# A change to a kernel

A Trainium2 kernel in raw Bass. Each change is traced through the code before it is run; then its result is given, and at the end why.

## The inputs

From the reference program:

~~~python
D_MODEL = 1024
BATCH = 1
SEQ = 1024
DEPTH = 1
DEC_BATCH = 8
DEC_SEQ = 4
PAST_LEN = 4096
PAGE_SIZE = 128
C_CONV = D_MODEL
CONV_WIDTH = 31
N_HEADS = 8
QK_NOPE = 128
QK_ROPE = 64
V_DIM = 128
Q_LORA = 384
KV_LORA = 256
ROPE_THETA = 10000.0
Q_BLOCK = 128
ATTN_SCALE = (QK_NOPE + QK_ROPE) ** -0.5
D_FF = 2816
FFN_CONV_WIDTH = 3
DN_ALPHA = (2.0 * DEPTH) ** 0.25
DN_BETA = (8.0 * DEPTH) ** -0.25
LN_EPS = 1e-5
RMS_EPS = 1e-6
SPLIT_Q = 2 * C_CONV
SPLIT_KV = SPLIT_Q + Q_LORA
SPLIT_KR = SPLIT_KV + KV_LORA
SPLIT_GATE = SPLIT_KR + QK_ROPE
IN_WIDTH = SPLIT_GATE + 2 * D_MODEL
POOL_NUM, POOL_DEN = 5, 4
kernel_name = 'hybrid_conformer_mla_convffn_deepnorm_step'
~~~

The reference program's inputs, by name, type and shape:

~~~text
x_prompt: float32 [1, 1024, 1024]
x_sample: float32 [8, 4, 1024]
cache_kv_latent: float32 [1, 320, 128, 256]
cache_k_rope: float32 [1, 320, 128, 64]
state_conv: float32 [1, 8, 30, 1024]
state_ffn_conv: float32 [1, 8, 2, 5632]
page_table: int32 [8, 32]
w_in: float32 [1, 1024, 4800]
b_in: float32 [1, 4800]
conv_dw_w: float32 [1, 31, 1024]
conv_dw_b: float32 [1, 1024]
conv_ln_g: float32 [1, 1024]
conv_ln_b: float32 [1, 1024]
w_conv_out: float32 [1, 1024, 1024]
q_norm_g: float32 [1, 384]
w_uq: float32 [1, 384, 1536]
kv_norm_g: float32 [1, 256]
w_uk: float32 [1, 256, 8, 128]
w_uv: float32 [1, 256, 8, 128]
w_mla_out: float32 [1, 1024, 1024]
w_mix_out: float32 [1, 1024, 1024]
ln1_g: float32 [1, 1024]
ln1_b: float32 [1, 1024]
w_up: float32 [1, 1024, 5632]
ffn_dw_w: float32 [1, 3, 5632]
ffn_dw_b: float32 [1, 5632]
w_down: float32 [1, 2816, 1024]
ln2_g: float32 [1, 1024]
ln2_b: float32 [1, 1024]
~~~

## The kernel

This version passes the check below. Parts that the changes do not touch are left out, as marked.

~~~python
from contextlib import ExitStack
import numpy as np
import concourse.bass as bass
from concourse import mybir
F32 = mybir.dt.float32
F32R = mybir.dt.float32r
BF16 = mybir.dt.bfloat16
I32 = mybir.dt.int32
ALU = mybir.AluOpType
ACT = mybir.ActivationFunctionType
AX = mybir.AxisListType
P = 128
D = 1024
S = 1024
NB, NT = 8, 4
NS = NB * NT
T = S + NS
CW = 31
FW = 3
H = 8
DN, DR, DV = 128, 64, 128
QL, KL = 384, 256
PAST, PAGE = 4096, 128
# ... lines 24 to 32 left out
NEG = -1.0e30
MT = D // P
CH = T // 3
KT = D // P
FT = F // P
HALO = CW - 1
KEEP = HALO + NS
V_A, V_GL, V_Q, V_KV, V_KR = 0, 8, 16, 19, 21
V_GA, V_GB, V_CB, V_LG, V_LB, V_QG, V_KG, V_FB = 22, 30, 38, 46, 54, 62, 65, 67
# ... lines 42 to 44 left out
def program(nc, A, O):
    ctx = ExitStack()
    with ctx:
        base0 = (nc.sbuf_base + 63) // 64 * 64
        top = nc.sbuf_usable_end
        def at(name, shape, dt, off):
            size = int(np.prod(shape[1:])) * (2 if dt == BF16 else 4)
            assert base0 + off + size <= top, (name, base0 + off + size, top)
            return nc.alloc_sbuf_tensor_at(name, shape, dt, offset=base0 + off)
        def sem(name):
            return ctx.enter_context(nc.semaphore(name))
        ident = at("ident", [P, P], F32, 0)
        maskc = at("maskc", [P, P], F32, 512)
        ones = at("ones", [P, P], F32, 1024)
# ... lines 59 to 64 left out
        RAW, HL = 2, 4
        R0 = 4480
        wraw = at("wraw", [P, RAW, D], F32, R0)
# ... lines 68 to 73 stand in the diff
        u = at("u", [P, MT, T], F32, R1 + 2 * XB)
        sl = at("sl", [P, MT, T], F32R, R1 + 2 * XB)
        sh = at("sh", [P, MT, T], F32R, R1 + 3 * XB)
        Y = R1 + 3 * XB
# ... lines 78 to 84 left out
        Z = R1 + 4 * XB
# ... lines 86 to 95 left out
        psx = [ctx.enter_context(nc.psum_tensor(f"ps{n}", [P, 3, 512], F32)) for n in "ab"]
        pst = ctx.enter_context(nc.psum_tensor("pst", [P, 2, 512], F32))
# ... lines 98 to 116 left out
        rk = at("rk", [P, T], F32, X0 + 63360)
# ... lines 118 to 120 left out
        U0 = X0 + 2 * XB
# ... lines 122 to 130 left out
        knh = at("knh", [P, S], F32R, U0 + 50176)
        knl = at("knl", [P, S], F32R, U0 + 54272)
        vh = at("vh", [P, 8, P], F32R, U0 + 58368)
        vl = at("vl", [P, 8, P], F32R, U0 + 62464)
        pbuf = [at(f"pbuf{j}", [P, S], F32, Z + 16896 + j * 4096) for j in range(2)]
# ... lines 136 to 170 stand in the diff
        mgl = at("mgl", [P, MT, T], F32R, X0 + 3 * XB)
        mt = (stat, s1)
        res = at("res", [P, MT, T], F32, X0)
        frows = at("frows", [NB * (FW - 1), 2 * F], F32, X0 + XB)
        pfx = at("pfx", [P, 2 * FT, NB, FW - 1], F32, Z + 25344)
# ... lines 176 to 250 left out
        pv_done = sem("pv_done")
        o_read = sem("pv_read")
        smp_in = sem("sample_tables_in")
        idx_done = sem("page_rows_known")
# ... lines 255 to 280 stand in the diff
        vl_done = sem("v_lo_done")
        gm_in = [sem(f"gate_b_and_merged_a_in{j}") for j in range(2)]
# ... lines 283 to 314 left out
        y_b = sem("ln2_bias_done")
        y_out = [sem(f"y_out{j}") for j in range(4)]
# ... lines 317 to 328 stand in the diff
            ring[name] = (j, uses[j])
            uses[j] += 1
        U1A = list(uses)
        uses = [uses[0] + 2 * MT, uses[1] + 2 * MT]
        for k, name in enumerate(("kv0", "kv1", "mean", "kr", "q0", "var", "q1", "q2", "ya0", "ya1",
# ... lines 334 to 367 left out
        w_in_v = A["w_in"].rearrange("l (k p) c -> p (l k) c", p=P)
        w_co_v = A["w_conv_out"].rearrange("l (k p) c -> p (l k) c", p=P)
        def slot3(t, n):
            return t[:, n % t.shape[1], :].rearrange("p (k c) -> p k c", c=P)
        def split(x):
# ... lines 373 to 378 stand in the diff
            for t in range(4):
                sp.dma_start(xrow[t][:, :], A["x_prompt"][0, t * P:(t + 1) * P, :]).then_inc(x_in[t], 16)
                if t == 0:
                    sp.dma_start(ident[:, :], A["c_ident"]).then_inc(c_in, 16)
            for t in range(4, 9):
                sp.wait_ge(x_hi, t - 3)
                if t < 8:
                    sp.dma_start(xrow[t % 4][:, :], A["x_prompt"][0, t * P:(t + 1) * P, :]).then_inc(x_in[t % 4], 16)
                else:
                    sp.dma_start(xrow[0][0:NS, :], A["x_sample"].rearrange("b t c -> (b t) c")).then_inc(x_in[0], 16)
            sp.dma_start(maskc[:, :], A["c_mask"]).then_inc(c2_in, 16)
            def load(n, src):
                sp.wait_ge(lo_done, n + 1)
                sp.dma_start(slot3(wraw, n % RAW), src).then_inc(raw_in[n % RAW], 16)
# ... lines 393 to 437 left out
            with sp.Fori(0, H) as h:
                sp.wait_ge(lo_done, 2 * h + (N2 + 1))
                s0, s1_ = slot3(wraw, N2), slot3(wraw, N2 + 1)
                sp.dma_start(s0[:, 0:3, :], uq[:, :, bass.ds(h * HQ, DN)]).then_inc(raw_in[0], 16)
                for c, w, f in kr_parts:
                    sp.dma_start(s0[:, 3:6, c:c + w], uq[:, :, bass.ds(h * HQ + (DN + f), w)]).then_inc(hq_in, 16)
                sp.dma_start(s0[:, 6:8, :], uk[:, :, bass.ds(h * DN, DN)]).then_inc(hq_in, 16)
                sp.wait_ge(lo_done, 2 * h + (N2 + 2))
                sp.dma_start(s1_[:, 0:2, :], uv[:, :, bass.ds(h * DV, DV)]).then_inc(raw_in[1], 16)
# ... lines 447 to 449 left out
            def w_next(n):
# ... lines 451 to 454 left out
                else:
                    c = ((n - N5) // 2) * P + ((n - N5) % 2) * F
                    load(n, w_up_v[:, :, c:c + P])
            def merge_in(m):
                sp.dma_start(tmp[m % 2][:, :], gb_d[m]).then_inc(gm_in[m % 2], 16)
# ... lines 460 to 466 stand in the diff
                sp.wait_ge(stg_out[j], 16 * (MT + 4))
            merge_in(0)
            merge_in(1)
            for m in range(MT):
                w_next(N3 + m + 2)
# ... lines 472 to 476 left out
            sp.dma_start(frows[:, :], A["state_ffn_conv"][0].rearrange("b t c -> (b t) c")).then_inc(fr_in, 16)
# ... lines 478 to 483 left out
            def ffn_load(g, kind):
                n, ns = blk(g, kind)
                sp.wait_ge(lo_done, n + 1)
                if kind in (DOWN0, DOWN1):
                    cols = slice(0, D // 2) if kind == DOWN0 else slice(D // 2, D)
                    rows_ = slice(FT - 2, FT) if g == "last" else bass.ds(g[0] * 4 + 2 * g[1], 2)
                    dst = wraw[:, ns % RAW, :].rearrange("p (k c) -> p k c", k=2)
# ... lines 491 to 508 left out
            for t in range(9):
                n = P if t < 8 else NS
                sp.wait_ge(y_b, t + 1)
                dst = O["y_p"][0, t * P:(t + 1) * P, :] if t < 8 else O["y_s"].rearrange("b t c -> (b t) c")
# ... lines 513 to 522 left out
        def _(act):
# ... lines 524 to 551 left out
            with act.Fori(0, MT // 2) as i:
                for s in range(2):
                    m = 2 * i + s
                    for t in range(4):
# ... lines 556 to 559 left out
                        if t == 0:
# ... lines 561 to 566 left out
                            nc.scalar.activation(split(g_ext[s][:, HALO:]), acc(0), ACT.Identity,
                                                 bias=vec[:, bass.ds(m + V_A, 1)]).then_inc(free[0], 1)
                        elif t == 1:
                            act.wait_ge(w_used, 4 * m + (HL + 2))
                            nc.scalar.activation(split(sg[s][:, :]), acc(1), ACT.Sigmoid,
                                                 bias=vec[:, bass.ds(m + V_GL, 1)]).then_inc(free[1], 1)
# ... lines 573 to 720 left out
            def act_head(h, s, more):
                for i in range(10):
                    if i < 8:
# ... lines 724 to 726 left out
                        src = psx[i % 2][:, :, :].rearrange("p b n -> p (b n)")[:, 0:n]
                        nc.scalar.activation(pbuf[i % 2][:, 0:n], src, ACT.Exp, bias=nmx[:, i:i + 1],
                                             accum_out=rs[:, i:i + 1]).then_inc(free[i % 2], 1)
# ... lines 730 to 741 left out
                    if i >= 3 and i % 2 == 1:
                        a_ = (i - 3) // 2
                        act.wait_ge(pv_done, 4 * h + (a_ + 2))
                        nc.scalar.activation(vt[:, bass.ds(h, 1), a_ * 2 * P:(a_ + 1) * 2 * P].rearrange("p o n -> p (o n)"),
                                             psx[a_ % 2][:, 2, 0:2 * P], ACT.Copy).then_inc(o_read, 1)
# ... lines 747 to 751 left out
            act.sem_inc(o_read, 2)
            act_project(0, 0)
            act_values(0, 0)
            with act.Fori(0, H // 2 - 1) as i:
                for s in range(2):
                    act_head(2 * i + s, s, True)
            act_head(H - 2, 0, True)
# ... lines 759 to 789 stand in the diff
            act.wait_ge(vs_read, 1)
            for m in range(MT):
                nc.scalar.activation(vth[:, m, :], vt[:, m, :], ACT.Copy).then_inc(vh_done, 1)
            for m in range(MT):
                hi(N3 + m + 2)
# ... lines 795 to 811 left out
            for m in range(MT):
                act.wait_ge(l1_n, m + 1)
                nc.scalar.activation(res[:, m, :], res[:, m, :], ACT.Identity, scale=vec[:, V_L1G + m:V_L1G + m + 1],
                                     bias=vec[:, V_L1B + m:V_L1B + m + 1]).then_inc(l1_x, 1)
# ... lines 816 to 831 left out
            def act_ffn(g):
                for kind in kinds(g):
# ... lines 834 to 849 left out
                    new = ue[v][:, FW - 1 + S:].rearrange("p (b t) -> p b t", t=NT)
# ... lines 851 to 882 left out
        def _(pool):
# ... lines 884 to 889 left out
            def lo(n):
                pool.wait_ge(hi_done, n + 1)
                nc.gpsimd.tensor_tensor(wlo[:, n % HL, :], wraw[:, n % RAW, :], whi[:, n % HL, :].bitcast(F32),
                                        ALU.subtract).then_inc(lo_done, 1)
            with pool.Fori(0, MT) as m:
                for t in range(4):
                    pool.wait_ge(hi_done, 4 * m + (t + 1))
                    nc.gpsimd.tensor_tensor(wlo[:, t, :], wraw[:, t % RAW, :], whi[:, t, :].bitcast(F32),
                                            ALU.subtract).then_inc(lo_done, 1)
# ... lines 899 to 902 left out
            with pool.Fori(0, H // 2) as i:
                for s in range(2):
                    for v, w in ((0, D), (1, 2 * P)):
                        n = N2 + 2 * s + v
                        pool.wait_ge(hi_done, 4 * i + (n + 1))
# ... lines 908 to 934 stand in the diff
                for kind in kinds(g):
                    n, ns = blk(g, kind)
                    pool.wait_ge(hi_done, n + 3)
                    nc.gpsimd.tensor_tensor(wlo[:, (ns + 2) % HL, :], wraw[:, (ns + 2) % RAW, :],
                                            whi[:, (ns + 2) % HL, :].bitcast(F32), ALU.subtract).then_inc(lo_done, 1)
# ... lines 940 to 944 left out
            for t in range(9):
                n = P if t < 8 else NS
                pool.wait_ge(y_g, t + 1)
                nc.gpsimd.tensor_tensor(yrow[t % 4][0:n, :], yrow[t % 4][0:n, :], b2[0:n, :], ALU.add).then_inc(y_b, 1)
        @block.vector
        def _(dve):
            nc.vector.memset(ones[:, :], 1.0).then_inc(ones_set, 1)
            nc.vector.memset(s1[:, :], 0.0)
            dve.sem_inc(free[0], 1)
            dve.sem_inc(free[1], 1)
            dve.sem_inc(conv_done, 2)
            for t in range(9):
                n = P if t < 8 else NS
                src = psx[t % 2][:, 0:2, :].rearrange("p b (k n) -> p (b k) n", n=P)[:, :, 0:n]
# ... lines 959 to 1114 left out
            def dve_head(h, s, more):
                for i in range(9):
                    if i:
# ... lines 1118 to 1122 left out
                        nc.vector.tensor_scalar(pbuf[q % 2][:, 0:n], pbuf[q % 2][:, 0:n], rr[:, q:q + 1], None,
                                                ALU.mult).then_inc(p_done, 1)
                    if i < 8:
                        dve.wait_ge(s_done, 8 * h + (i + 1))
                        src = psx[i % 2][:, :, :].rearrange("p b n -> p (b n)")[:, 0:(i + 1) * P]
                        nc.vector.reduce_max(nmx[:, i:i + 1], src, axis=AX.X, negate=True).then_inc(mx_done, 1)
# ... lines 1129 to 1141 left out
            dve.sem_inc(pt_lo, 2)
            dve.wait_ge(orow_r, 10)
# ... lines 1144 to 1151 stand in the diff
                    dve_head(2 * i + s, s, True)
            dve_head(H - 2, 0, True)
# ... lines 1154 to 1232 stand in the diff
                                        ).then_inc(vl_done, 1)
            def merged_lo(m):
                dve.wait_ge(mh_done, m + 1)
                nc.vector.tensor_tensor(mgl[:, m, :], mt[m % 2][:, :], mgh[:, m, :].bitcast(F32), ALU.subtract
                                        ).then_inc(ml_done, 1)
            for m in range(MT):
                dve.wait_ge(w_used, N3 + m + HL + 1)
# ... lines 1240 to 1246 left out
                nc.vector.tensor_tensor(mt[m % 2][:, :], mt[m % 2][:, :], stg[m % 2][:, :], ALU.add).then_inc(mg_done, 1)
# ... lines 1248 to 1283 left out
            def ffn_conv(g, kind):
# ... lines 1285 to 1288 left out
                bias = vec[:, V_FB + f:V_FB + f + 1] if g == "first" else vec[:, bass.ds(f + V_FB, 1)]
# ... lines 1290 to 1294 left out
                for part_ in range(2):
                    if part_:
                        dve.wait_ge(se_set, 2 * q + (2 if v else 1))
                    for k in range(FW):
                        h = h_s if part_ else h_p
                        src = se[v][:, :, k:k + NT] if part_ else ue[v][:, k:k + S]
# ... lines 1301 to 1386 left out
        def _(pe):
# ... lines 1388 to 1485 left out
            def mm3(out, pairs, first=True, last=True):
                steps = [(w, x) for wh, wl, xh_, xl_ in pairs for w, x in ((wh, xh_), (wh, xl_), (wl, xh_))]
# ... lines 1488 to 1566 left out
            pe.sem_inc(t_done, 3)
            pe.sem_inc(pv_done, 1)
            pe_project(0, 0)
            pe_values(0, 0)
            with pe.Fori(0, H // 2 - 1) as i:
                for s in range(2):
# ... lines 1573 to 1580 stand in the diff
                if r >= 2:
                    pe.wait_ge(ql_r, r - 1)
                for v in range(4):
                    h, k = 2 * r + v // 2, v % 2
                    last = nc.tensor.transpose(pst[:, r % 2, v * P:(v + 1) * P], wukp[:, k, h * DN:(h + 1) * DN], ident[:, :])
# ... lines 1586 to 1590 left out
            for k in range(2):
                for h in range(H):
# ... lines 1593 to 1677 stand in the diff
                                            ol[:, k, :, h * NT:(h + 1) * NT], start=k == 0, stop=k == 1)
            last.then_inc(vs_done, 1)
            for m in range(MT):
                weighed(N3 + m, f"mla{m}", vth, vtl, vl_done if m == 0 else None)
# ... lines 1682 to 1757 left out
def constants():
# ... lines 1759 to 1762 left out
    rope = np.concatenate([cos, cos, -sin, sin], 0)
    mask = np.where(np.arange(P)[None, :] > np.arange(P)[:, None], NEG, 0.0).astype(np.float32)
    new = np.full((NS, NB, H, NT), NEG, np.float32)
    for b in range(NB):
# ... lines 1767 to 1775 stand in the diff
    nc = _bacc.Bacc("TRN2", target_bir_lowering=False, num_devices=1)
    arrays, ins, outs = {}, {}, {}
# ... lines 1778 to 1788 left out
~~~

## The check

Each version is built for the chip and then run in the instruction-level simulator with its race detector on. The run must end, and the outputs must be finite and agree with the reference within bounds. A version can fail by a data race, a semaphore race, a deadlock, NaN or inf, wrong values, a read of memory that it has not written, or a refusal by the build. The simulator fills memory that was never written with NaN and refuses most reads of bytes that still belong to an earlier tile.

## Change 1, to the kernel above

~~~diff
--- before.py
+++ after.py
@@ -68,6 +68,12 @@
         whi = at("whi", [P, HL, D], F32R, R0 + 8192)
         wlo = at("wlo", [P, HL, D], F32R, R0 + 24576)
         R1 = R0 + 40960
+        N1B = 4 * MT
+        N1C = N1B + 6
+        N2 = N1C + MT
+        N3 = N2 + 2 * H
+        N4 = N3 + MT
+        N5 = N4 + MT
         XB = MT * T * 4
         xh = at("xh", [P, MT, T], F32R, R1)
         xl = at("xl", [P, MT, T], F32R, R1 + XB)
@@ -136,35 +142,39 @@
         qsn = at("qsn", [P, H, NS], F32, Z + 25088)
         qsr = at("qsr", [P, H, NS], F32, Z + 26112)
         cnr = at("cnr", [NS, KL], F32, Z + 27136)
-        mnew = at("mnew", [NS, NB, H * NT], F32, Z + 28160)
+        mnew = at("mnew", [H * NT, NB, NS], F32, Z + 28160)
         cnT = at("cnT", [P, 2, NS], F32, Z + 29184)
         krT = at("krT", [DR, NS], F32, Z + 29440)
-        idx = at("idx", [P, NB, 5], I32, Z + 29568)
+        idx = at("idx", [P, NB, 4], I32, Z + 29568)
         ptb = at("ptb", [P, NB], I32, Z + 29728)
-        part = at("part", [P, 5], F32, Z + 29760)
+        part = at("part", [P, 4], F32, Z + 29760)
         nmx = at("nmx", [P, 8], F32, Z + 29792)
         rs = at("rs", [P, 8], F32, Z + 29824)
         rr = at("rr", [P, 8], F32, Z + 29856)
         HT = H * NT
         NTL = PAST // P
         cb = [at(f"cb{j}", [P, NTL, KL], F32, X0 + j * 32768) for j in range(2)]
-        kb = [at(f"kb{j}", [P, NTL, DR], F32, Z + j * 8192) for j in range(2)]
+        A0 = U0 + XB
+        rk2 = [at(f"rk{j}", [P, 512], F32R, A0 + j * 2048) for j in range(2)]
+        px = at("px", [P, NTL, HT], F32, A0 + 4096)
+        kb = at("kb", [P, NTL, DR], F32, A0 + 8192)
+        sc = [at(f"sc{j}", [HT, PAST + NS], F32, A0 + 16384 + j * 16512) for j in range(2)]
+        qc = [at(f"qc{j}", [P, 6, P], F32R, A0 + 49408 + j * 3072) for j in range(2)]
+        qall = at("qall", [P, 3, NB, HT], F32, A0 + 55552)
+        orw = at("orw", [HT, KL], F32, Z + 29888)
+        qcf = [at(f"qcf{j}", [P, 3, HT], F32, Z + 30912 + j * 384) for j in range(2)]
+        mxc = [at(f"mxc{j}", [HT, 9], F32, Z + 31680 + j * 64) for j in range(2)]
+        nms = at("nms", [HT, 2], F32, Z + 31808)
+        rsu = at("rsu", [HT, 2], F32, Z + 31840)
+        ris = at("ris", [HT, 2], F32, Z + 31872)
+        pn = at("pn", [NS, HT], F32, Z + 31904)
+        assert N3 % HL == 2
+        cth = [whi[:, j, :].rearrange("p (k n) -> p k n", k=2) for j in range(2)]
+        ctl = [wlo[:, j, :].rearrange("p (k n) -> p k n", k=2) for j in range(2)]
         wukp = at("wukp", [P, 2, H * DN], F32, X0 + 32768)
-        wukT = at("wukT", [P, H, 2, P], F32, Z + 16384)
+        wukT = at("wukT", [P, H, 2, P], F32, A0 + 16384)
         ol = at("ol", [P, 2, NB, HT], F32, X0 + 65536)
-        ct = [at(f"ct{j}", [P, 8, P], F32, U0 + 33792 + j * 4096) for j in range(2)]
-        rt = at("rt", [P, 4, P], F32, U0 + 41984)
-        px = [at(f"px{j}", [P, NTL, HT], F32, U0 + 44032 + j * 4096) for j in range(2)]
-        wuvp = at("wuvp", [P, 2, H * DV], F32, U0 + 52224)
-        qall = at("qall", [P, 4, NB, HT], F32, U0 + 60416)
-        qcur = [at(f"qcur{j}", [P, 4, HT], F32, U0 + 64512 + j * 512) for j in range(2)]
-        m1 = at("m1", [P, HT], F32, U0 + 65536)
-        bcs = at("bcs", [P, HT], F32, U0 + 65664)
-        rs1 = at("rs1", [P, HT], F32, U0 + 65792)
-        rb = at("rb", [P, HT], F32, U0 + 65920)
-        dg = at("dg", [HT, HT], F32, U0 + 66048)
-        sn = at("sn", [NS, HT], F32, U0 + 66176)
-        mxr = at("mxr", [HT, 1], F32, U0 + 66304)
+        wuvp = at("wuvp", [P, 2, H * DV], F32, A0 + 16384)
         vth = at("vth", [P, MT, T], F32R, X0)
         vtl = at("vtl", [P, MT, T], F32R, X0 + XB)
         mgh = at("mgh", [P, MT, T], F32R, U0)
@@ -255,26 +265,29 @@
         wuk_in = sem("w_uk_in")
         wuv_in = sem("w_uv_in")
         c_in_q = [[sem(f"cache{j}_in{g}") for g in range(4)] for j in range(2)]
-        k_in = [sem(f"cache_rope{j}_in") for j in range(2)]
+        k_in = [sem(f"cache_rope_in{g}") for g in range(4)]
         ql_t = sem("w_uk_transposed")
         ql_r = sem("w_uk_read")
         ql_p = sem("q_latent_done")
         ql_c = sem("q_latent_read")
         qc_done = sem("sample_queries_set")
         ct_done = sem("cache_transposed")
-        ct_c = sem("cache_latent_read")
-        ct_k = sem("cache_rope_read")
+        kr_h = sem("cache_rope_hi_done")
+        kr_l = sem("cache_rope_lo_done")
+        ct_h = sem("cache_latent_hi_done")
+        ct_l = sem("cache_latent_lo_done")
         sc_done = sem("sample_scores_done")
-        new_done = sem("new_scores_done")
-        m1_done = sem("lane_max_done")
-        mt_done = sem("lane_max_transposed")
-        dg_done = sem("max_diagonal")
-        bc_done = sem("max_broadcast")
-        sub_done = sem("scores_shifted")
+        sc_c = sem("sample_scores_copied")
+        mx_c = sem("chunk_max_done")
+        mf_done = sem("sample_max_done")
         ex_done = sem("sample_exp_done")
-        rs_done = sem("lane_sums_done")
-        spv_done = sem("sample_pv_done")
-        ol_done = sem("sample_out_done")
+        nw_done = sem("new_scores_done")
+        nw_read = sem("new_scores_read")
+        spt_done = sem("sample_prob_transposed")
+        spt_e = sem("sample_prob_read")
+        pn_e = sem("new_prob_read")
+        spv_done = sem("sample_pv_steps")
+        or_done = sem("sample_out_scaled")
         vs_done = sem("sample_v_done")
         vs_read = sem("sample_v_read")
         vh_done = sem("v_hi_done")
@@ -317,12 +330,6 @@
         kf_t = sem("ffn_rows_transposed")
         kf_r = sem("ffn_rows_read")
         ffn_out = sem("ffn_state_out")
-        N1B = 4 * MT
-        N1C = N1B + 6
-        N2 = N1C + MT
-        N3 = N2 + 2 * H
-        N4 = N3 + MT
-        N5 = N4 + MT
         uses = [5, 4]
         ring = {}
         def take(name, j):
@@ -373,6 +380,9 @@
             return x.rearrange("p (c n) -> p c n", n=CH)
         gate_cols = (0, D, C_G + D, C_G)
         kr_parts = ((0, 64, 0), (64, 32, 32), (96, 32, 0))
+        def place(j, g):
+            return (j + g + (g >= 2)) % 2
+        W = psx[1][:, 2, :]
         block = ctx.enter_context(nc.Block())
         @block.sync
         def _(sp):
@@ -460,7 +470,7 @@
                 sp.dma_start(stg[m % 2][:, :], ma_d[m]).then_inc(gm_in[m % 2], 16)
             w_next(N3)
             w_next(N3 + 1)
-            sp.wait_ge(spv_done, NB + 2)
+            sp.wait_ge(vs_done, 1)
             sp.wait_ge(ma_out[0], 16 * (MT // 2 + 1))
             sp.wait_ge(ma_out[1], 16 * (MT // 2 + 1))
             for j in range(2):
@@ -759,31 +769,51 @@
             act_head(H - 1, 1, False)
             act.wait_ge(pv_done, 4 * H + 1)
             act.dma_start(wukp[:, :, :], A["w_uk"][0].rearrange("(k p) h n -> p k (h n)", p=P)).then_inc(wuk_in, 16)
-            act.dma_start(wuvp[:, :, :], A["w_uv"][0].rearrange("(k p) h n -> p k (h n)", p=P)).then_inc(wuv_in, 16)
             hi(N3)
             hi(N3 + 1)
             for r in range(4):
                 act.wait_ge(ql_t, r + 1)
                 nc.scalar.activation(wukT[:, 2 * r:2 * r + 2, :, :].rearrange("p h k n -> p (h k n)"),
                                      pst[:, r % 2, :], ACT.Copy).then_inc(ql_r, 1)
-            def act_sample(b, j, first):
+            def evac_hi(b, j, g, first):
+                act.wait_ge(ct_done, 8 * b + (g + 1))
+                if g >= 2 or not first:
+                    act.wait_ge(sc_done, 8 * b + (g - 1))
+                nc.scalar.activation(rk2[g % 2][0:DR, :], psx[0][0:DR, 2, :], ACT.Copy).then_inc(kr_h, 1)
+                nc.scalar.activation(cth[g % 2], psx[place(j, g)][:, 0:2, :], ACT.Copy).then_inc(ct_h, 1)
+            def copy_scores(b, j, g):
+                act.wait_ge(sc_done, 8 * b + (g + 1))
+                nc.scalar.activation(sc[j][:, g * 512:(g + 1) * 512], pst[0:HT, g % 2, :], ACT.Copy).then_inc(sc_c, 1)
+            def act_exp(b, j):
+                act.wait_ge(mf_done, 2 * b + 2)
+                act.wait_ge(sc_c, 8 * b + 8)
+                nc.scalar.activation(sc[j][:, :], sc[j][:, :], ACT.Exp, bias=nms[:, j:j + 1], accum_out=rsu[:, j:j + 1]
+                                     ).then_inc(ex_done, 1)
+            def prob_read(b, x):
+                act.wait_ge(spt_done, b + 1)
+                nc.scalar.activation(px[:, :, :].rearrange("p t q -> p (t q)").rearrange("p (b n) -> p b n", b=2),
+                                     psx[x][:, 0:2, :], ACT.Copy).then_inc(spt_e, 1)
+            def act_sample(b, j, first=False):
                 for g in range(8):
-                    act.wait_ge(ct_done, 8 * b + (g + 1))
-                    act.wait_ge(sc_done, 8 * b + (g + 1))
-                    nc.scalar.activation(ct[g % 2][:, 0:8, :].rearrange("p (b k) n -> p b (k n)", b=2),
-                                         psx[g % 2][:, 0:2, :], ACT.Copy).then_inc(ct_c, 1)
-                    if g == 1 and not first:
-                        act_exp(b - 1, 1 - j)
-            def act_exp(b, j):
-                act.wait_ge(sub_done, 3 * b + 4)
-                nc.scalar.activation(px[j][:, :, :], px[j][:, :, :], ACT.Exp).then_inc(ex_done, 1)
-                nc.scalar.activation(sn[:, :], sn[:, :], ACT.Exp).then_inc(ex_done, 1)
+                    evac_hi(b, j, g, first)
+                    if g == 1:
+                        if not first:
+                            act_exp(b - 1, 1 - j)
+                        copy_scores(b, j, 0)
+                        if not first:
+                            prob_read(b - 1, (j + 2) % 2)
+                    elif g > 1:
+                        copy_scores(b, j, g - 1)
+                copy_scores(b, j, 7)
+            act.wait_ge(ql_p, 1)
             act_sample(0, 0, True)
             with act.Fori(0, NB // 2 - 1) as i:
-                act_sample(2 * i + 1, 1, False)
-                act_sample(2 * i + 2, 0, False)
-            act_sample(NB - 1, 1, False)
+                act_sample(2 * i + 1, 1)
+                act_sample(2 * i + 2, 0)
+            act_sample(NB - 1, 1)
+            act.dma_start(wuvp[:, :, :], A["w_uv"][0].rearrange("(k p) h n -> p k (h n)", p=P)).then_inc(wuv_in, 16)
             act_exp(NB - 1, 1)
+            prob_read(NB - 1, 0)
             act.wait_ge(vs_done, 1)
             nc.scalar.activation(vt[:, :, S:], pst[:, 0, 0:H * NS].rearrange("p (h n) -> p h n", h=H), ACT.Copy
                                  ).then_inc(vs_read, 1)
@@ -908,27 +938,29 @@
                         nc.gpsimd.tensor_tensor(wlo[:, n % HL, 0:w], wraw[:, v, 0:w],
                                                 whi[:, n % HL, 0:w].bitcast(F32), ALU.subtract).then_inc(lo_done, 1)
             kv_rows = A["cache_kv_latent"].rearrange("l g (a r) c -> (l g a) (r c)", r=8)
-            kr_rows = A["cache_k_rope"].rearrange("l g (a r) c -> (l g a) (r c)", r=32)
-            def gather(b, j):
-                pool.indirect_dma_start(kb[j][:, :, :].rearrange("p t c -> p (t c)"), None, kr_rows,
-                                        bass.IndirectOffsetOnAxis(ap=idx[:, b, 4:5], axis=0)
-                                        ).then_inc(k_in[j], 16)
-                for g in range(4):
-                    pool.indirect_dma_start(cb[j][:, 8 * g:8 * g + 8, :].rearrange("p t c -> p (t c)"), None, kv_rows,
-                                            bass.IndirectOffsetOnAxis(ap=idx[:, b, g:g + 1], axis=0)
-                                            ).then_inc(c_in_q[j][g], 16)
-            pool.wait_ge(idx_done, 5)
+            kr_rows = A["cache_k_rope"].rearrange("l g (a r) c -> (l g a) (r c)", r=8)
+            def gather(b, g):
+                pool.indirect_dma_start(kb[:, 8 * g:8 * g + 8, :].rearrange("p t c -> p (t c)"), None, kr_rows,
+                                        bass.IndirectOffsetOnAxis(ap=idx[:, b, g:g + 1], axis=0)).then_inc(k_in[g], 16)
+                if b >= 2:
+                    pool.wait_ge(spv_done, 6 * (b - 2) + (2, 3, 4, 6)[g])
+                pool.indirect_dma_start(cb[b % 2][:, 8 * g:8 * g + 8, :].rearrange("p t c -> p (t c)"), None, kv_rows,
+                                        bass.IndirectOffsetOnAxis(ap=idx[:, b, g:g + 1], axis=0)
+                                        ).then_inc(c_in_q[b % 2][g], 16)
+            pool.wait_ge(idx_done, 4)
             pool.wait_ge(s_done, 8 * H)
+            pool.wait_ge(pv_done, 4 * H + 1)
             pool.wait_ge(orow_out[0], 32 * 5)
             pool.wait_ge(orow_out[1], 32 * 4)
+            for g in range(4):
+                gather(0, g)
             lo(N3)
             lo(N3 + 1)
-            gather(0, 0)
             pool.wait_ge(ql_t, 4)
-            gather(1, 1)
-            for b in range(2, NB):
-                pool.wait_ge(spv_done, b + 1)
-                gather(b, b % 2)
+            for b in range(1, NB):
+                for g in range(4):
+                    pool.wait_ge(ct_done, 8 * (b - 1) + 2 * g + 2)
+                    gather(b, g)
             for n in range(N3 + 2, N5 + 2):
                 lo(n)
             def pool_ffn(g):
@@ -1144,8 +1176,8 @@
             dve_project(0, 0)
             dve_values(0, 0)
             dve.wait_ge(smp_in, 16 * 3)
-            for g in range(5):
-                nc.vector.tensor_scalar(idx[:, :, g], ptb[:, :], 16.0 if g < 4 else 4.0, part[:, g:g + 1],
+            for g in range(4):
+                nc.vector.tensor_scalar(idx[:, :, g], ptb[:, :], 16.0, part[:, g:g + 1],
                                         ALU.mult, ALU.add).then_inc(idx_done, 1)
             with dve.Fori(0, H // 2 - 1) as i:
                 for s in range(2):
@@ -1154,79 +1186,80 @@
             dve_head(H - 1, 1, False)
             dve.wait_ge(pv_done, 4 * H + 1)
             hbt = lambda x: x.rearrange("p (h b t) -> p b h t", h=H, b=NB)
-            for r in range(2):
-                rows_ = slice(r * DR, (r + 1) * DR)
-                nc.vector.memset(qall[rows_, 3 - r, :, :], 0.0)
-                nc.vector.tensor_copy(qall[rows_, 2 + r, :, :].rearrange("p b (h t) -> p b h t", h=H),
-                                      qsr[rows_, :, :].rearrange("p h n -> p (h n)").rearrange(
-                                          "p (h b t) -> p b h t", h=H, b=NB)).then_inc(ql_c, 1)
+            nc.vector.tensor_copy(qall[:, 2, :, :].rearrange("p b (h t) -> p b h t", h=H),
+                                  hbt(qsr[:, :, :].rearrange("p h n -> p (h n)"))).then_inc(ql_c, 1)
+            for j in range(2):
+                nc.vector.tensor_scalar(qc[j][:, :, HT:], ident[:, HT:].unsqueeze(1).to_broadcast([P, 6, P - HT]), 0.0,
+                                        None, ALU.mult).then_inc(qc_done, 1)
             dve.wait_ge(ql_p, 1)
             for k in range(2):
                 nc.vector.tensor_copy(qall[:, k, :, :].rearrange("p b (h t) -> p b h t", h=H),
                                       hbt(psx[0][:, 0, k * H * NS:(k + 1) * H * NS])).then_inc(ql_c, 1)
-            tq = lambda x: x.rearrange("p b n -> p (b n)").rearrange("p (t q) -> p t q", q=HT)
-            W = psx[1][:, 2, :]
-            def rope_evac(b, g):
-                dve.wait_ge(ct_done, 8 * b + (2 * g + 1))
-                dve.wait_ge(sc_done, 8 * b + (2 * g + 2))
-                nc.vector.tensor_copy(rt[:, :, :], psx[0][:, 2, :].rearrange("p (k n) -> p k n", n=P)).then_inc(ct_k, 1)
-            def lane_max(b):
-                dve.wait_ge(sc_done, 8 * b + 10)
-                nc.vector.reduce_max(m1[:, :], tq(pst[:, :, :]).rearrange("p t q -> p q t"), axis=AX.X).then_inc(m1_done, 1)
-                dve.wait_ge(new_done, b + 1)
-                nc.vector.tensor_tensor(sn[:, :], W[0:NS, 256:256 + HT],
-                                        mnew[:, bass.ds(b, 1), :].rearrange("p o n -> p (o n)"), ALU.add).then_inc(m1_done, 1)
-                dve.wait_ge(m1_done, 3 * b + 2)
-                nc.vector.tensor_tensor(m1[0:NS, :], m1[0:NS, :], sn[:, :], ALU.max).then_inc(m1_done, 1)
-            def shift(b, j):
-                dve.wait_ge(mt_done, b + 1)
-                nc.vector.reduce_max(mxr[:, :], W[0:HT, 288:416], axis=AX.X).then_inc(dg_done, 1)
-                dve.wait_ge(dg_done, 2 * b + 1)
-                nc.vector.tensor_scalar(dg[:, :], ident[0:HT, 0:HT], mxr[:, 0:1], None, ALU.mult).then_inc(dg_done, 1)
-                dve.wait_ge(bc_done, b + 1)
-                nc.vector.tensor_copy(bcs[:, :], W[:, 0:HT]).then_inc(sub_done, 1)
-                dve.wait_ge(sub_done, 3 * b + 2)
-                dve.wait_ge(spv_done, b + 1)
-                nc.vector.tensor_tensor(px[j][:, :, :], tq(pst[:, :, :]),
-                                        bcs[:, :].unsqueeze(1).to_broadcast([P, NTL, HT]), ALU.subtract
-                                        ).then_inc(sub_done, 1)
-                nc.vector.tensor_tensor(sn[:, :], sn[:, :], bcs[0:NS, :], ALU.subtract).then_inc(sub_done, 1)
-            def lane_sums(b, j):
-                dve.wait_ge(ex_done, 2 * b + 2)
-                nc.vector.reduce_sum(rs1[:, :], px[j][:, :, :].rearrange("p t q -> p q t"), axis=AX.X).then_inc(rs_done, 1)
-                dve.wait_ge(rs_done, 2 * b + 1)
-                nc.vector.tensor_tensor(rs1[0:NS, :], rs1[0:NS, :], sn[:, :], ALU.add).then_inc(rs_done, 1)
-            def normalise(b):
-                dve.wait_ge(spv_done, b + 3)
-                nc.vector.reciprocal(rb[:, :], W[:, 32:32 + HT]).then_inc(ol_done, 1)
-                dve.wait_ge(ol_done, 2 * b + 2)
-                nc.vector.tensor_tensor(ol[:, :, bass.ds(b, 1), :].rearrange("p k o n -> p k (o n)"),
-                                        W[:, 64:64 + 2 * HT].rearrange("p (k n) -> p k n", k=2),
-                                        rb[:, :].unsqueeze(1).to_broadcast([P, 2, HT]), ALU.mult).then_inc(ol_done, 1)
-            def dve_sample(b, j, first):
-                nc.vector.tensor_copy(qcur[j][:, :, :], qall[:, :, bass.ds(b, 1), :].rearrange("p k o n -> p k (o n)")
-                                      ).then_inc(qc_done, 1)
-                rope_evac(b, 0)
+            def queries(b, j):
+                src = qall[:, :, bass.ds(b, 1), :].rearrange("p k o n -> p k (o n)")
+                nc.vector.tensor_copy(qc[j][:, 0:3, 0:HT], src).then_inc(qc_done, 1)
+                dve.wait_ge(qc_done, 3 * b + 3)
+                nc.vector.tensor_tensor(qc[j][:, 3:6, 0:HT], src, qc[j][:, 0:3, 0:HT].bitcast(F32), ALU.subtract
+                                        ).then_inc(qc_done, 1)
+                nc.vector.tensor_copy(qcf[j][:, :, :], src).then_inc(qc_done, 1)
+            def out_read(b):
+                return nc.vector.tensor_copy(ol[:, :, bass.ds(b, 1), :].rearrange("p k o n -> p k (o n)"),
+                                             W[:, 320:320 + 2 * HT].rearrange("p (k n) -> p k n", k=2))
+            def evac_lo(j, b, g):
+                dve.wait_ge(kr_h, 8 * b + (g + 1))
+                nc.vector.tensor_tensor(rk2[g % 2][DR:P, :], psx[0][0:DR, 2, :], rk2[g % 2][0:DR, :].bitcast(F32),
+                                        ALU.subtract).then_inc(kr_l, 1)
+                dve.wait_ge(ct_h, 8 * b + (g + 1))
+                nc.vector.tensor_tensor(ctl[g % 2], psx[place(j, g)][:, 0:2, :], cth[g % 2].bitcast(F32),
+                                        ALU.subtract).then_inc(ct_l, 1)
+            def chunk_max(b, j, g):
+                dve.wait_ge(sc_c, 8 * b + (g + 1))
+                nc.vector.reduce_max(mxc[j][:, g:g + 1], sc[j][:, g * 512:(g + 1) * 512], axis=AX.X).then_inc(mx_c, 1)
+            def scale_out(b, j):
+                dve.wait_ge(spv_done, 6 * b + 6)
+                nc.vector.tensor_scalar(orw[:, :], W[0:HT, 0:KL], ris[:, j:j + 1], None, ALU.mult).then_inc(or_done, 1)
+            def inverse_sum(b, j):
+                dve.wait_ge(spt_done, b + 1)
+                nc.vector.reciprocal(ris[:, j:j + 1], rsu[:, j:j + 1])
+                nc.vector.tensor_copy(pn[:, :], W[0:NS, 288:288 + HT]).then_inc(pn_e, 1)
+            def dve_sample(b, j, first=False, second=False, last=False):
+                dve.wait_ge(nw_done, b + 1)
+                if not (first or second):
+                    out_read(b - 2)
+                nc.vector.tensor_tensor(sc[j][:, PAST:], W[0:HT, 256:256 + NS],
+                                        mnew[:, bass.ds(b, 1), :].rearrange("p o n -> p (o n)"), ALU.add
+                                        ).then_inc(nw_read, 1)
+                for g in range(8):
+                    evac_lo(j, b, g)
+                    if g:
+                        chunk_max(b, j, g - 1)
+                    if g == 1 and not first:
+                        inverse_sum(b - 1, 1 - j)
+                if not last:
+                    queries(b + 1, 1 - j)
+                chunk_max(b, j, 7)
+                dve.wait_ge(nw_read, b + 1)
+                nc.vector.reduce_max(mxc[j][:, 8:9], sc[j][:, PAST:], axis=AX.X).then_inc(mf_done, 1)
+                dve.wait_ge(mf_done, 2 * b + 1)
+                dve.wait_ge(mx_c, 8 * b + 8)
+                nc.vector.reduce_max(nms[:, j:j + 1], mxc[j][:, :], axis=AX.X, negate=True).then_inc(mf_done, 1)
                 if not first:
-                    shift(b - 1, 1 - j)
-                rope_evac(b, 1)
-                if not first:
-                    lane_sums(b - 1, 1 - j)
-                    normalise(b - 1)
-                rope_evac(b, 2)
-                rope_evac(b, 3)
-                lane_max(b)
-            dve.sem_inc(sub_done, 1)
-            dve.sem_inc(ol_done, 1)
-            dve.wait_ge(ql_c, 4)
-            dve_sample(0, 0, True)
-            with dve.Fori(0, NB // 2 - 1) as i:
-                dve_sample(2 * i + 1, 1, False)
-                dve_sample(2 * i + 2, 0, False)
-            dve_sample(NB - 1, 1, False)
-            shift(NB - 1, 1)
-            lane_sums(NB - 1, 1)
-            normalise(NB - 1)
+                    scale_out(b - 1, 1 - j)
+            dve.wait_ge(ql_c, 3)
+            queries(0, 0)
+            dve_sample(0, 0, first=True)
+            dve_sample(1, 1, second=True)
+            with dve.Fori(1, NB // 2 - 1) as i:
+                dve_sample(2 * i, 0)
+                dve_sample(2 * i + 1, 1)
+            dve_sample(NB - 2, 0)
+            dve_sample(NB - 1, 1, last=True)
+            dve.wait_ge(nw_done, NB + 1)
+            out_read(NB - 2).then_inc(nw_read, 1)
+            inverse_sum(NB - 1, 1)
+            scale_out(NB - 1, 1)
+            dve.wait_ge(nw_done, NB + 2)
+            out_read(NB - 1).then_inc(nw_read, 1)
             for m in range(MT):
                 dve.wait_ge(vh_done, m + 1)
                 nc.vector.tensor_tensor(vtl[:, m, :], vt[:, m, :], vth[:, m, :].bitcast(F32), ALU.subtract
@@ -1573,8 +1606,6 @@
                     pe_head(2 * i + s, s, True)
             pe_head(H - 2, 0, True)
             pe_head(H - 1, 1, False)
-            pe.sem_inc(sc_done, 2)
-            pe.sem_inc(spv_done, 2)
             pe.wait_ge(wuk_in, 16)
             pe.wait_ge(pt_lo, 12 * H + 2)
             for r in range(4):
@@ -1593,85 +1624,97 @@
                     last = nc.tensor.matmul(psx[0][:, 0, (k * H + h) * NS:(k * H + h + 1) * NS], wukT[:, h, k, :],
                                             qsn[:, h, :], start=True, stop=True)
             last.then_inc(ql_p, 1)
-            pe.wait_ge(ql_c, 4)
-            W = psx[1][:, 2, :]
-            def turn(b, j, g):
+            pe.wait_ge(ql_c, 3)
+            def head(b, j, new=True, out=True):
+                if out:
+                    pe.wait_ge(or_done, b - 1)
+                if new:
+                    pe.wait_ge(qc_done, 3 * b + 5)
+                    dst = W[0:HT, 256:256 + NS]
+                    for k in range(2):
+                        nc.tensor.matmul(dst, qcf[j][:, k, :], cnT[:, k, :], start=k == 0, stop=False)
+                    last = nc.tensor.matmul(dst, qcf[j][0:DR, 2, :], krT[:, :], start=False, stop=True)
+                if out:
+                    for k in range(2):
+                        last = nc.tensor.transpose(W[:, 320 + k * HT:320 + (k + 1) * HT], orw[:, k * P:(k + 1) * P],
+                                                   ident[0:HT, 0:HT])
+                last.then_inc(nw_done, 1)
+            def turn(b, j, g, first, half):
                 if g % 2 == 0:
-                    pe.wait_ge(c_in_q[j][g // 2], (b // 2) * 16 + 16 if isinstance(b, int) else half(b, j) * 16 + 16)
-                if g == 0:
-                    pe.wait_ge(k_in[j], (b // 2) * 16 + 16 if isinstance(b, int) else half(b, j) * 16 + 16)
-                dst = psx[g % 2]
-                for v in range(4 if g % 2 == 0 else 0):
-                    nc.tensor.transpose(psx[0][:, 2, v * P:(v + 1) * P],
-                                        kb[j][:, 4 * g + 2 * v:4 * g + 2 * v + 2, :].rearrange("p t c -> p (t c)"),
-                                        ident[:, :])
+                    pe.wait_ge(c_in_q[j][g // 2], 16 * half + 16)
+                    pe.wait_ge(k_in[g // 2], 16 * b + 16)
+                if g == 3 and not first:
+                    pe.wait_ge(spt_e, b)
+                elif g >= 2 or not first:
+                    pe.wait_ge(ct_l, 8 * b + (-1, 0, 2, 1, 3, 4, 5, 6)[g])
+                dst = psx[place(j, g)]
                 for v in range(4):
                     for k in range(2):
-                        last = nc.tensor.transpose(dst[:, k, v * P:(v + 1) * P],
-                                                   cb[j][:, 4 * g + v, k * P:(k + 1) * P], ident[:, :])
+                        if v == 3 and k == 1:
+                            if g or not first:
+                                pe.wait_ge(kr_l, 8 * b + g)
+                            if g == 2 and not first:
+                                pe.wait_ge(ex_done, b)
+                                pe.wait_ge(nw_read, b + 1)
+                        nc.tensor.transpose(dst[:, k, v * P:(v + 1) * P], cb[j][:, 4 * g + v, k * P:(k + 1) * P], ident[:, :])
+                for v in range(4):
+                    last = nc.tensor.transpose(psx[0][0:DR, 2, v * P:(v + 1) * P], kb[:, 4 * g + v, :], ident[:, :])
                 last.then_inc(ct_done, 1)
-            def scores(b, j, g):
-                pe.wait_ge(ct_c, 8 * b + (g + 1))
-                pe.wait_ge(ct_k, 4 * b + (g // 2 + 1))
-                if g == 0:
-                    pe.wait_ge(qc_done, b + 1)
-                for v in range(4):
-                    t = 4 * g + v
-                    out = pst[:, t // 16, (t % 16) * HT:(t % 16 + 1) * HT]
-                    for k in range(2):
-                        nc.tensor.matmul(out, ct[g % 2][:, 4 * k + v, :], qcur[j][:, k, :],
-                                         start=k == 0, stop=False)
-                    last = nc.tensor.matmul(out, rt[:, 2 * (g % 2) + v // 2, :], qcur[j][:, 2 + v % 2, :],
-                                            start=False, stop=True)
+            def scores(b, j, g, first):
+                pe.wait_ge(kr_l, 8 * b + (g + 1))
+                pe.wait_ge(ct_l, 8 * b + (g + 1))
+                if g >= 2 or not first:
+                    pe.wait_ge(sc_c, 8 * b + (g - 1))
+                out = pst[:, g % 2, :]
+                q = qc[j]
+                steps = [(q[:, k, :], cth[g % 2][:, k, :]) for k in range(2)]
+                steps += [(q[:, k, :], ctl[g % 2][:, k, :]) for k in range(2)]
+                steps += [(q[:, 3 + k, :], cth[g % 2][:, k, :]) for k in range(2)]
+                steps += [(q[:, 2, :], rk2[g % 2][:, :]), (q[:, 5, :], rk2[g % 2][:, :])]
+                for k, (w, x) in enumerate(steps):
+                    last = nc.tensor.matmul(out, w, x, start=k == 0, stop=k == len(steps) - 1)
                 last.then_inc(sc_done, 1)
-            def new_scores(b, j):
-                pe.wait_ge(ol_done, 2 * b + 1)
-                out = W[0:NS, 256:256 + HT]
-                for k in range(2):
-                    nc.tensor.matmul(out, cnT[:, k, :], qcur[j][:, k, :], start=k == 0, stop=False)
-                nc.tensor.matmul(out, krT[:, :], qcur[j][0:DR, 2, :], start=False, stop=True
-                                 ).then_inc(new_done, 1)
-            def maxima(b):
-                pe.wait_ge(m1_done, 3 * b + 3)
-                nc.tensor.transpose(W[0:HT, 288:416], m1[:, :], ident[:, :]).then_inc(mt_done, 1)
-                pe.wait_ge(dg_done, 2 * b + 2)
-                nc.tensor.matmul(W[:, 0:HT], ones[0:HT, :], dg[:, :], start=True, stop=True).then_inc(bc_done, 1)
-            def values(b, j):
-                pe.wait_ge(rs_done, 2 * b + 2)
-                nc.tensor.matmul(W[:, 32:32 + HT], ones[:, :], rs1[:, :], start=True, stop=True)
-                for k in range(2):
-                    out = W[:, 64 + k * HT:64 + (k + 1) * HT]
-                    for t in range(NTL):
-                        nc.tensor.matmul(out, cb[j][:, t, k * P:(k + 1) * P], px[j][:, t, :], start=t == 0, stop=False)
-                    last = nc.tensor.matmul(out, cnr[:, k * P:(k + 1) * P], sn[:, :], start=False, stop=True)
+            def prob_turn(b, j, x):
+                for t in range(NTL):
+                    nc.tensor.transpose(psx[x][:, t // 16, (t % 16) * HT:(t % 16 + 1) * HT], sc[j][:, t * P:(t + 1) * P],
+                                        ident[0:HT, 0:HT])
+                nc.tensor.transpose(W[0:NS, 288:288 + HT], sc[j][:, PAST:], ident[0:HT, 0:HT]).then_inc(spt_done, 1)
+            def values(b, j, v):
+                if v == 0:
+                    pe.wait_ge(spt_e, b + 1)
+                    pe.wait_ge(pn_e, b + 1)
+                for t in range(6 * v, min(6 * v + 6, NTL + 1)):
+                    w, x = (px[:, t, :], cb[j][:, t, :]) if t < NTL else (pn[:, :], cnr[:, :])
+                    last = nc.tensor.matmul(W[0:HT, 0:KL], w, x, start=t == 0, stop=t == NTL)
                 last.then_inc(spv_done, 1)
-            def pe_sample(b, j, first):
-                turn(b, j, 0)
-                turn(b, j, 1)
-                if not first:
-                    maxima(b - 1)
-                    pe.wait_ge(sub_done, 3 * (b - 1) + 3)
+            def pe_sample(b, j, half, first=False, second=False):
+                head(b, j, out=not (first or second))
+                turn(b, j, 0, first, half)
+                turn(b, j, 1, first, half)
                 for g in range(8):
-                    scores(b, j, g)
+                    scores(b, j, g, first)
+                    if g >= 2 and not first:
+                        values(b - 1, 1 - j, g - 2)
                     if g + 2 < 8:
-                        turn(b, j, g + 2)
-                    if g == 1 and not first:
-                        values(b - 1, 1 - j)
-                new_scores(b, j)
-            half_of = {}
-            def half(b, j):
-                return half_of[j]
-            pe_sample(0, 0, True)
-            with pe.Fori(0, NB // 2 - 1) as i:
-                half_of[1], half_of[0] = i, i + 1
-                pe_sample(2 * i + 1, 1, False)
-                pe_sample(2 * i + 2, 0, False)
-            pe_sample(NB - 1, 1, False)
-            maxima(NB - 1)
-            values(NB - 1, 1)
+                        turn(b, j, g + 2, first, half)
+                    if g == 0 and not first:
+                        prob_turn(b - 1, 1 - j, j)
+            pe.wait_ge(qc_done, 5)
+            pe_sample(0, 0, 0, first=True)
+            pe_sample(1, 1, 0, second=True)
+            with pe.Fori(1, NB // 2) as i:
+                pe_sample(2 * i, 0, i)
+                pe_sample(2 * i + 1, 1, i)
+            head(NB, 0, new=False)
+            pe.wait_ge(ct_l, 8 * NB)
+            pe.wait_ge(ex_done, NB)
+            pe.wait_ge(nw_read, NB + 1)
+            prob_turn(NB - 1, 1, 0)
+            for v in range(6):
+                values(NB - 1, 1, v)
+            head(NB + 1, 1, new=False)
             pe.wait_ge(wuv_in, 16)
-            pe.wait_ge(ol_done, 2 * NB + 1)
-            pe.wait_ge(sub_done, 3 * NB + 1)
+            pe.wait_ge(nw_read, NB + 2)
             for h in range(H):
                 for k in range(2):
                     last = nc.tensor.matmul(pst[:, 0, h * NS:(h + 1) * NS], wuvp[:, k, h * DV:(h + 1) * DV],
@@ -1767,9 +1810,9 @@
         for t in range(NT):
             new[b * NT:b * NT + t + 1, b, :, t] = 0.0
     a = np.arange(P)[:, None] % 4
-    part = np.concatenate([4 * a + np.arange(4)[None, :], a], 1)
+    part = 4 * a + np.arange(4)[None, :]
     return {"c_ident": np.eye(P, dtype=np.float32), "c_mask": mask, "c_rope": rope,
-            "c_new": new.reshape(NS, NB, H * NT), "c_part": part.astype(np.float32)}
+            "c_new": np.ascontiguousarray(new.reshape(NS, NB, H * NT).T), "c_part": part.astype(np.float32)}
 def kernel(**inputs):
     import concourse.bacc as _bacc
     from concourse.bass_utils import run_bass_kernel_spmd as _run
~~~

### Trace

1. Hunks in order.
- 68, 317: N1B..N5 move up; N3 = 32+6+8+16 = 62, so N3 % HL = 2.
- 136: `mnew` becomes [32, 8, 32]; `idx`, `part` have 4 columns; new `rk2`, `px`, `kb`, `sc`, `qc`, `qall` at A0, `orw`..`pn` at Z+29888; `cth`/`ctl` alias `whi`/`wlo` slots 0, 1; `wukT`, `wuvp` alias `sc[0]`.
- 255: `k_in` becomes four semaphores; new sample semaphores.
- 373: `place`, W = psx[1] bank 2.
- 460: SP waits `vs_done`.
- 759: ACT sample stage; `wuvp` load moved late.
- 908: gathers per quarter.
- 1144, 1154: index loop; DVE sample stage.
- 1573, 1593: pre-increments of `sc_done`, `spv_done` go; PE sample stage.
- 1767: `part` and `c_new` reshaped.

2. Space. XB = 33792. `qall` ends at A0+55552+3072 = A0+58624. Z is R1+4·XB, and `wuvp` previously sat at U0+52224. With `xh` at R1 and `vth` at X0, X0 = R1 would give A0 = Z, and `sc[0]` (Z+16384..Z+32896) would cover `qsn`, `cnr`, `mnew`, `idx`, `orw`. The definition of X0 is left out. R1 = 45440; `knh` at U0+50176..U0+66560 and `pbuf` at Z+16896 are live together, and Z may be rebound in the omitted lines, so no overlap is shown.

3. Constants. `new` has shape (NS, NB, H, NT), reshaped to (32, 8, 32); `.T` reverses the axes to (HT, NB, NS), which matches `mnew`. `kr_rows` with r=8 has the same row numbering as `kv_rows`; index 16·page+4a+g; row width 8·64 = 512 floats equals `kb[:, 8g:8g+8, :]`.

4. `qc_done` counts. Two increments from the zeroing, then three per `queries`. `queries(0)`: hi makes 3, wait 3b+3 = 3, lo 4, `qcf` 5. PE waits 3b+5: 5, 8, ... 26 for b=7. Total 2+24 = 26, consistent. Does `queries(b+1, 1-j)` overwrite `qc[1-j]` while PE reads it? The last reader is `scores(b-1, 7)`; DVE has waited on `sc_c` ≥ 8b+7, later than it.

5. PSUM placement. `place(0,g)` for g=0..7: 0,1,1,0,1,0,1,0; for j=1 the inverse. `turn` waits on `ct_l`: g=2 uses the buffer of g=1, needs 8b+2, table gives 2. g=4 (buffer of g=2) needs 3; g=5 needs 4; g=6 5; g=7 6. g=0 has place j; previous sample 1-j put g=7 at 1-j and g=6 at j, whose count is 8(b-1)+7 = 8b-1, matched. g=1 needs 8b, matched. g=3 first: buffer of g=0, wait 1. g=3 otherwise: buffer j holds `prob_turn(b-1, ., j)`, wait `spt_e` ≥ b. `prob_turn` writes psx[j] after `scores(b,0)` waited `ct_l` ≥ 8b+1, so g=0's reads are done.

6. Rope bank psx[0] bank 2. PE waits `kr_l` ≥ 8b+g before overwriting; `kr_l` follows `kr_h`. ACT then DVE read it in order through `kr_h`. ACT rewrites `rk2[g%2]`, `cth` after `sc_done` ≥ 8b+g-1, i.e. `scores` two steps back, which waited on DVE's reads. DVE's writes of `ctl` and upper `rk2` follow through ACT's semaphores. In `evac_lo`'s rope subtraction one input is PSUM and one SBUF, both on partitions 0..63, output 64..127.

7. Deadlock? b≥1, PE: head, turn0, turn1, scores0, turn2 (needs `ct_l` 8b+2, `ex_done` b, `nw_read` b+1), `prob_turn`. ACT: evac 0, evac 1, `act_exp(b-1)` (`mf_done` 2b, posted before `scale_out(b-2)`), copy 0, `prob_read` waits `spt_done` b, then evac 2. DVE: `nw_read`, lo 0, lo 1, `chunk_max(0)`, `inverse_sum` waits `spt_done` b. PE needs nothing later than these before `prob_turn`. `scores1` waits `sc_c` 8b. `values(b-1,0)` follows scores2 and needs `spt_e`, `pn_e` = b, both posted. `head(b)` waits `or_done` ≥ b-1, from `scale_out(b-2)` at the end of `dve_sample(b-1)`, needing `spv_done` 6(b-1), posted in `pe_sample(b-1)`. Pool: `gather(b,g)` waits `ct_done` 8(b-1)+2g+2 and `spv_done` 6(b-2)+(2,3,4,6); quarter 0 ends at t=7 (v=1, count 2), quarter 1 at t=15 (3), quarter 2 at t=23 (4), quarter 3 at t=31 (6). All come during `pe_sample(b-1)`. No cycle.

8. Bank W. `head(b)` writes W after `or_done` (last DVE read, `scale_out`). DVE's `out_read(b-2)` and the mask add precede `nw_read`; PE's next write (`prob_turn`) waits `nw_read` b+1. `values` waits `pn_e`. For b=1, `head(1)` has out=False and waits only `qc_done` ≥ 8; `queries(1)` comes after the mask add of b=0 on DVE, with waits between. The values group opens with `start` after the transposes and no other W write falls inside it.

9. `inverse_sum`: `nc.vector.reciprocal(ris...)` carries no increment, and `scale_out` reads `ris` as a pointer scalar. The next instruction, the `pn` copy, increments `pn_e`; PE waits on it, and `scale_out` waits `spv_done` afterwards. The Trainium skill's page "VectorE: DVE Perf Modes" says an intervening DVE operation or a semaphore removes the stale read; both stand here. `rsu` is ordered by `ex_done` → PE → `spt_done`. `out_read` without increment is covered the same way by the later `nw_read`.

10. `sc[j]` reuse. DVE writes `sc[j][:, PAST:]` after `nw_done` b+1, later on PE than `prob_turn(b-2)`. ACT copies after `sc_done`. For b=0, `sc[0]` overlays `wukT`, last read by the matmuls before `ql_p`; `nw_done` and `sc_done` follow.

11. The moved `wuvp` load. It covers A0+16384..+24576, inside `sc[0]` columns 0..2047. It issues after `act_sample(7,1)`. Readers of `sc[0]` columns 0..2047: `act_exp(6)`, `prob_turn(6)`, `chunk_max(6)`. ACT has waited `sc_done` ≥ 64 from `scores(7,7)`, after `prob_turn(6)` on PE, and `spt_done` ≥ 7, which follows `ex_done` 7 and `mf_done` 14. All closed. `sc[0]` lives on partitions 0..31 and has no later writer.

12. `whi`/`wlo` slots. `hi(62)`, `hi(63)` use slots 2, 3; `cth` uses 0, 1. `hi(64)` comes after `vs_done`; `lo(64)` waits on it. The first `cth` write follows `ct_done` 1, after all head matmuls. `kb` gathers wait `pv_done` 33, and `kb`, `qc` overlay head-phase buffers; DVE also waits `pv_done` 33 before zeroing `qc`. `cb[1]` waits `ql_t` 4.

13. Tail. `head(8)` waits `or_done` 7 and posts `nw_done` 9; `out_read(6)` posts `nw_read` 9; PE then runs `prob_turn(7,1,0)` after `ct_l` 64, `ex_done` 8. `head(9)` waits `or_done` 8, posts 10; `nw_read` 10 = NB+2. The final `pst` bank 0 write: its last read, `copy_scores(7,6)`, precedes `ex_done` 8. `k_in[g]` waits 16b+16 with one DMA in flight, since the next is issued after `ct_done`. Scores write M=128 × 512 columns; `qc` columns 32.. are zeroed from `ident`·0; the last step adds q_lo·k_lo, which is correct.

14. Weighing. No fault shows in the printed lines. The riskiest accesses are the `wuvp` load over `sc[0]`, closed by `act.wait_ge(spt_done, b + 1)` at b=6, and the incrementless `ris` write, closed by `pn_e`. The A0 layout depends on omitted lines. The forecast is a pass.

Verdict before the run: it passes the check (chance of passing: 62 in 100).

### Result

The version passed the check.

## Why change 1 passed

A near version failed with a data race:

~~~text
PsumBankConflict: PSUM bank conflict (core 0): PE WRITE(psb) and the earlier DVE READ(psb) both use PSUM bank 5, partitions 0-31, and nothing orders them: the earlier instruction is DVE instruction #1269 and engine PE is only synchronized with DVE instructions through #1268.
Prior Instruction I-4910 : DVE TensorCopy wait:S[new_scores_done]>=9 out=[dt.float32@ol_156_set+192:[[512, 128], [256, 2], [1, 32]]] in=[dt.float32@psb_set+1344:[[1536, 128], [1, 64]]] 
[cut]
~~~

From that version to this one:

~~~diff
--- before.py
+++ after.py
@@ -1204,6 +1204,6 @@
                 nc.vector.tensor_copy(qcf[j][:, :, :], src).then_inc(qc_done, 1)
             def out_read(b):
-                nc.vector.tensor_copy(ol[:, :, bass.ds(b, 1), :].rearrange("p k o n -> p k (o n)"),
-                                      W[:, 320:320 + 2 * HT].rearrange("p (k n) -> p k n", k=2))
+                return nc.vector.tensor_copy(ol[:, :, bass.ds(b, 1), :].rearrange("p k o n -> p k (o n)"),
+                                             W[:, 320:320 + 2 * HT].rearrange("p (k n) -> p k n", k=2))
             def evac_lo(j, b, g):
                 dve.wait_ge(kr_h, 8 * b + (g + 1))
@@ -1256,10 +1256,9 @@
             dve_sample(NB - 1, 1, last=True)
             dve.wait_ge(nw_done, NB + 1)
-            out_read(NB - 2)
+            out_read(NB - 2).then_inc(nw_read, 1)
             inverse_sum(NB - 1, 1)
             scale_out(NB - 1, 1)
             dve.wait_ge(nw_done, NB + 2)
-            nc.vector.tensor_copy(ol[:, :, NB - 1, :], W[:, 320:320 + 2 * HT].rearrange("p (k n) -> p k n", k=2)
-                                  ).then_inc(nw_read, 1)
+            out_read(NB - 1).then_inc(nw_read, 1)
             for m in range(MT):
                 dve.wait_ge(vh_done, m + 1)
@@ -1710,4 +1709,5 @@
             pe.wait_ge(ct_l, 8 * NB)
             pe.wait_ge(ex_done, NB)
+            pe.wait_ge(nw_read, NB + 1)
             prob_turn(NB - 1, 1, 0)
             for v in range(6):
@@ -1715,5 +1715,5 @@
             head(NB + 1, 1, new=False)
             pe.wait_ge(wuv_in, 16)
-            pe.wait_ge(nw_read, NB + 1)
+            pe.wait_ge(nw_read, NB + 2)
             for h in range(H):
                 for k in range(2):
~~~

The tightest place is the end of the sample stage, on W = `psx[1][:, 2, :]`. With two tensors of three banks it is likely the bank 5 of the message. `out_read(NB - 2)` copies W columns 320..383, and the final `prob_turn(NB - 1, 1, 0)` transposes into `W[0:NS, 288:288 + HT]`, partitions 0-31. The columns differ, but the Trainium skill's page "PSUM — Partial Sum Buffer" states that two engines on one bank and quadrant collide whatever the addresses. The message applies the same rule.

Inside the loop, the `out_read` without an increment precedes the mask add, which increments `nw_read`, and `turn` waits for `nw_read` ≥ b+1 before `prob_turn`. The tail has no mask add. In the near version the copy waited for `new_scores_done` ≥ 9 (NB+1) and posted nothing, while PE, after the `or_done` 7 wait of `head(NB)`, waited only on `ct_l` 64 and `ex_done` 8. I-4910 shows that wait, and its source offset 1344 is 2·512+320. PE was synchronized through #1268, one short of the copy at #1269. The PE instruction is cut from the message; it is likely the last transpose of `prob_turn`.

Here `out_read(NB - 2).then_inc(nw_read, 1)` posts 9, and `pe.wait_ge(nw_read, NB + 1)` holds PE until then. The extra increment moves the last wait to NB+2 = 10. The chip was not run.

The trace in hindsight. Step 13 held the deciding count, `out_read(6)` posting `nw_read` 9 before `prob_turn(7,1,0)`, but listed only `ct_l` 64 and `ex_done` 8 as PE's waits and left out `pe.wait_ge(nw_read, NB + 1)`. Step 14 ranked two other accesses as riskiest.

Step 4 holds: the scores behind `sc_c` ≥ 8b+7 follow `scores(b-1, 7)` on PE, and for b=0 there is no earlier reader. Step 7 holds too; for b=1 there is simply no `scale_out(b-2)`.

Step 2 is false in "X0 = R1 would give A0 = Z": `U0 = X0 + 2 * XB` and `A0 = U0 + XB`, so it would give A0 = Z − XB. Then `sc[0]` would end at Z − 896 and `qall` at Z+24832, below `qsn` at Z+25088, so the overlap it feared does not follow. It also ends `knh` at U0+66560, which is the end of `vl`; `knh` ends at U0+54272. The value of X0 itself is left out, and the pass settles that doubt for the simulator. Step 12's `kb` and `qc` overlays rested on them too.

To carry over. Where a loop's PSUM read carries no increment and is covered by the next instruction's, check the peeled tail, where that instruction may be absent. Compare by bank and quadrant against the next PE write, not by column.
